# Encoder block: gated mixing, routed experts, per-layer embedding and row norms

A Trainium2 kernel in raw Bass, and a series of changes to it. Each change is traced through the code, then its result is given.

The kernel runs a transformer encoder block over 512 rows as a chain of blocks, in each of which every engine follows its own instruction stream and semaphores order them. Weights and activations are split into a high and a low part, and `product3` sums three matmuls per product in PSUM. `experts_block` loops over rounds of `CAP` token slots and 64 experts: the sync engine loads weights, the scalar and vector engines split them, the tensor engine multiplies, and Pool gathers and scatters rows. `Embedding` is the tail of that block: it projects `p`, loads the accumulated rows, gates them with a weight ring of four raw slots and four split slots, and normalises and stores four row tiles. Counts such as `gu_lo`, `lo_split`, `row_sum` and `normed` tell each engine how far the others have come.

## The inputs

The reference program's inputs, by name, type and shape:

~~~text
x: float32 [1, 512, 1024]
p: float32 [1, 1, 512, 256]
ln_in_g: float32 [1024]
ln_in_b: float32 [1024]
w_in: float32 [1, 1024, 4608]
sg_ln_g: float32 [1, 512]
sg_ln_b: float32 [1, 512]
sg_w_s: float32 [1, 4, 128, 128]
sg_b_s: float32 [1, 4, 128]
w_branch_a: float32 [1, 512, 1024]
w_branch_b: float32 [1, 512, 1024]
w_out: float32 [1, 1024, 1024]
ln1_g: float32 [1, 1024]
ln1_b: float32 [1, 1024]
router_w: float32 [1, 1024, 64]
router_bias: float32 [1, 64]
moe_w_gate: float32 [1, 64, 1024, 256]
moe_w_up: float32 [1, 64, 1024, 256]
moe_w_down: float32 [1, 64, 256, 1024]
sh_w_gate: float32 [1, 1024, 256]
sh_w_up: float32 [1, 1024, 256]
sh_w_down: float32 [1, 256, 1024]
ple_w_proj: float32 [1, 256, 1024]
ple_w_gate: float32 [1, 1024, 1024]
ln2_g: float32 [1, 1024]
ln2_b: float32 [1, 1024]
~~~

## The kernel

This version passes the check below. Parts that the changes do not touch are left out, as marked.

~~~python
from contextlib import ExitStack
import concourse.bass as bass
from concourse import mybir
P = 128
D = 1024
SEQ = 512
NT = SEQ // P
KD = D // P
SG = 512
SGG = 4
HEADS = 8
HD = 64
NE = 64
NGRP = 8
FF = 256
PLE = 256
LN_EPS = 1e-5
ALPHA = 2.0 ** 0.25
ROUTED_SCALE = 2.5
SLOTS = 96
FAR = 4096.0
HC = 2048
NSPLIT = 4
NRAW = 2
DENSE_PIECES = 26
# ... lines 26 to 30 left out
ALU = mybir.AluOpType
ACT = mybir.ActivationFunctionType
AX = mybir.AxisListType.X
KB = 1024
class Memory:
    def __init__(self, nc, base, cap):
        def at(name, shape, dtype, kib):
            return nc.alloc_sbuf_tensor_at(name, shape, dtype, offset=base + int(kib * KB))
# ... lines 39 to 124 left out
def make_constants(nc, m):
    with nc.semaphore("base_set") as base_set, nc.Block() as block:
        @block.gpsimd
        def _(pool):
            nc.gpsimd.memset(m.ident[:], 0.0).then_inc(base_set, 1)
            nc.gpsimd.memset(m.ident_bf[:], 0.0).then_inc(base_set, 1)
# ... lines 131 to 134 left out
            nc.gpsimd.memset(m.eps[:], LN_EPS)
            pool.wait_ge(base_set, 6)
            for eye in (m.ident, m.ident_bf):
                nc.gpsimd.affine_select(out=eye[:], in_=eye[:], compare_op=ALU.not_equal, fill=1.0, base=0,
# ... lines 139 to 147 left out
def deviation(nc, m, t):
    return nc.scalar.activation(m.rstd[:, t], m.mv[:, t, 1:2], ACT.Sqrt, bias=m.eps[:])
def scale_and_shift(nc, m, chained, t):
    chained(nc.vector.reciprocal(m.rstd[:, t], m.rstd[:, t]))
    return nc.vector.scalar_tensor_tensor(out=m.nmr[:, t], in0=m.mv[:, t, 0:1], scalar=-1.0, in1=m.rstd[:, t],
                                          op0=ALU.mult, op1=ALU.mult)
class NormSemaphores:
    def __init__(self, nc, ctx):
        def sem(name):
            return ctx.enter_context(nc.semaphore(f"norm_{name}"))
# ... lines 158 to 164 left out
class RowNorm:
    def __init__(self, nc, m, ps, s, banks=(0,)):
        self.nc, self.m, self.ps, self.s, self.banks = nc, m, ps, s, banks
        self.before = s.norms * NT
        self.affine_count = 32 * (s.norms + 1)
        s.norms += 1
    def load_affine(self, sp, gain, bias):
        sp.dma_start(self.m.ln_g[:], gain.partition_broadcast(P)).then_inc(self.s.affine_in, 16)
        sp.dma_start(self.m.ln_b[:], bias.partition_broadcast(P)).then_inc(self.s.affine_in, 16)
    def store(self, sp, t, rows):
        sp.wait_ge(self.s.normed, self.before + t + 1)
        sp.dma_start(rows[t * P:(t + 1) * P, :], self.m.x[:, t]).then_inc(self.s.rows_out, 16)
    def stored(self, sp):
        sp.wait_ge(self.s.rows_out, 16 * (self.before + NT))
    def chained(self, dve, ins):
        self.s.links += 1
        ins.then_inc(self.s.chain, 1)
        dve.wait_ge(self.s.chain, self.s.links)
    def statistics(self, dve, t):
        nc, m = self.nc, self.m
        nc.vector.bn_stats(m.stats[:, t, 0], m.x[:, t, 0:512])
        self.chained(dve, nc.vector.bn_stats(m.stats[:, t, 1], m.x[:, t, 512:D]))
        nc.vector.bn_aggr(m.mv[:, t], m.stats[:, t]).then_inc(self.s.moments, 1)
    def deviate(self, act, t):
        act.wait_ge(self.s.moments, self.before + t + 1)
        deviation(self.nc, self.m, t).then_inc(self.s.rooted, 1)
    def finish(self, dve, t):
        dve.wait_ge(self.s.rooted, self.before + t + 1)
        scale_and_shift(self.nc, self.m, lambda ins: self.chained(dve, ins), t).then_inc(self.s.stats_done, 1)
    def centre(self, act, t):
        m = self.m
        act.wait_ge(self.s.stats_done, self.before + t + 1)
        self.nc.scalar.activation(m.x[:, t], m.x[:, t], ACT.Identity, bias=m.nmr[:, t],
                                  scale=m.rstd[:, t]).then_inc(self.s.scaled, 1)
    def gain(self, dve, t):
        m = self.m
        if t == 0:
            dve.wait_ge(self.s.affine_in, self.affine_count)
        dve.wait_ge(self.s.scaled, self.before + t + 1)
        self.nc.vector.tensor_tensor(m.x[:, t], m.x[:, t], m.ln_g[:], ALU.mult).then_inc(self.s.gained, 1)
    def shift(self, eng, t, unit=None):
        m = self.m
        if t == 0:
            eng.wait_ge(self.s.affine_in, self.affine_count)
        eng.wait_ge(self.s.gained, self.before + t + 1)
        (unit or self.nc.gpsimd).tensor_tensor(m.x[:, t], m.x[:, t], m.ln_b[:], ALU.add).then_inc(self.s.normed, 1)
    def view(self, t):
        b = self.banks[t % len(self.banks)]
        return self.ps[:, b:b + 2].rearrange("p b (k n) -> p (b k) n", n=P)
    def turn(self, pe, t):
        b = self.banks[t % len(self.banks)]
        pe.wait_ge(self.s.normed, self.before + t + 1)
        if t >= len(self.banks):
            pe.wait_ge(self.s.lo_done, self.before + t + 1 - len(self.banks))
        for k in range(KD):
            last = self.nc.tensor.transpose(self.ps[:, b + k // 4, (k % 4) * P:(k % 4 + 1) * P],
                                            self.m.x[:, t, k::KD], self.m.ident[:])
        last.then_inc(self.s.turned, 1)
    def high_part(self, act, t):
        act.wait_ge(self.s.turned, self.before + t + 1)
        self.nc.scalar.activation(self.m.act_hi[:, :, t * P:(t + 1) * P], self.view(t),
                                  ACT.Copy).then_inc(self.s.hi_done, 1)
    def low_part(self, dve, t):
        m = self.m
        dve.wait_ge(self.s.hi_done, self.before + t + 1)
        self.nc.vector.tensor_tensor(m.act_lo[:, :, t * P:(t + 1) * P], self.view(t),
                                     m.act_hi[:, :, t * P:(t + 1) * P].bitcast(F32),
                                     ALU.subtract).then_inc(self.s.lo_done, 1)
def input_norm_block(nc, m, ps, s, a, h0, ring):
    norm = RowNorm(nc, m, ps, s, banks=(0, 2))
    with nc.Block() as block:
# ... lines 236 to 269 left out
        @block.gpsimd
        def _(pool):
            for t in range(NT):
                norm.shift(pool, t)
                if t in (1, 2):
                    ring.split_lo(pool, t - 1, nc.gpsimd)
        @block.tensor
        def _(pe):
            for t in range(NT):
                norm.turn(pe, t)
def dense_pieces(a):
    def columns(w, k, c, half):
        rows = k // 2
        return w.rearrange("(p k) n -> p k n", p=P)[:, half * rows:(half + 1) * rows, c * 512:(c + 1) * 512]
# ... lines 284 to 297 left out
class WeightRing:
    def __init__(self, nc, m, ctx, tag, pieces, raw):
        self.nc, self.m, self.pieces, self.raw = nc, m, pieces, raw
        self.slots = len(raw)
        self.loaded = [ctx.enter_context(nc.semaphore(f"{tag}_loaded{i}")) for i in range(self.slots)]
        self.hi_split = ctx.enter_context(nc.semaphore(f"{tag}_hi_split"))
        self.lo_split = ctx.enter_context(nc.semaphore(f"{tag}_lo_split"))
        self.freed = {}
    def load(self, sp, i):
        if i >= self.slots:
            sp.wait_ge(self.lo_split, i - self.slots + 1)
        dst = self.raw[i % self.slots].rearrange("p (k n) -> p k n", n=512)
        src = self.pieces[i]
        if not isinstance(src, tuple):
            sp.dma_start(dst, src).then_inc(self.loaded[i % self.slots], 16)
        else:
            sp.dma_start(dst[:, :, 0:FF], src[0]).then_inc(self.loaded[i % self.slots], 16)
            sp.dma_start(dst[:, :, FF:512], src[1]).then_inc(self.loaded[i % self.slots], 16)
    def loads_of(self, i):
        return 16 * sum(1 + isinstance(self.pieces[j], tuple) for j in range(i % self.slots, i + 1, self.slots))
    def split_hi(self, act, i):
        act.wait_ge(self.loaded[i % self.slots], self.loads_of(i))
        if i >= NSPLIT:
            act.wait_ge(*self.freed[i - NSPLIT])
        self.nc.scalar.activation(self.m.w_hi[:, i % NSPLIT], self.raw[i % self.slots],
                                  ACT.Copy).then_inc(self.hi_split, 1)
    def split_lo(self, eng, i, unit=None):
        eng.wait_ge(self.hi_split, i + 1)
        (unit or self.nc.vector).tensor_tensor(self.m.w_lo[:, i % NSPLIT], self.raw[i % self.slots],
                                     self.m.w_hi[:, i % NSPLIT].bitcast(F32),
                                     ALU.subtract).then_inc(self.lo_split, 1)
    def ready(self, pe, i):
        pe.wait_ge(self.lo_split, i + 1)
    def hi(self, i):
        return self.m.w_hi[:, i % NSPLIT].rearrange("p (k n) -> p k n", n=512)
    def lo(self, i):
        return self.m.w_lo[:, i % NSPLIT].rearrange("p (k n) -> p k n", n=512)
def product3(nc, out, x_hi, x_lo, w_hi, w_lo, first, last):
    nc.tensor.matmul(out, x_hi, w_hi, start=first, stop=False)
    nc.tensor.matmul(out, x_hi, w_lo, start=False, stop=False)
    return nc.tensor.matmul(out, x_lo, w_hi, start=False, stop=last)
def mix_block(nc, m, ps, a, ring):
    MAIN, SIDE, Z, TURN, YB = (0, 1), 2, (3, 4), (5, 6), 7
    NA = NT * HEADS
    with ExitStack() as ctx:
        def sem(name):
            return ctx.enter_context(nc.semaphore(f"mix_{name}"))
# ... lines 345 to 363 left out
        SPLIT_AFTER_STEP = {13: (14,), 15: (15,), 16: (16,), 29: (17,), 31: (18, 19)}
        SPLIT_AFTER_GATE = {10: (20,), 11: (21,), 12: (22,)}
        def width(s):
            return (s // HEADS + 1) * P
# ... lines 368 to 377 left out
        def _(pe):
            def unit_start(u):
                if u - 2 >= 8:
                    pe.wait_ge(copied, u - 2 - 8 + 1)
                elif u - 2 >= 0:
                    pe.wait_ge(gelu_out, u - 2 + 1)
# ... lines 384 to 477 left out
            def scores(s):
# ... lines 479 to 487 left out
                nc.tensor.matmul(ps[:, Z[s % 2], n - P:n], m.ident_bf[:], m.future_bf[:],
                                 start=False, stop=True).then_inc(z_ready, 1)
            def turn(s):
                pe.wait_ge(a_ready, s + 1)
                if s >= 2:
                    pe.wait_ge(aT_ready, s - 1)
                for c in range(width(s) // P):
                    last = nc.tensor.transpose(ps[:, TURN[s % 2], c * P:(c + 1) * P],
                                               m.sig_pos[:, s % 2, c * P:(c + 1) * P], m.ident[:])
                last.then_inc(a_turned, 1)
# ... lines 498 to 525 left out
        def turned_view(bank):
            return ps[:, bank].rearrange("p (k n) -> p k n", n=P)
# ... lines 528 to 554 left out
            def gate(g):
                act.wait_ge(gate_sum, g + 1)
                if g >= 2:
                    act.wait_ge(merged, g - 1)
                nc.scalar.activation(m.gate[:, g % 2], ps[:, MAIN[g % 2]], ACT.Sigmoid).then_inc(gate_ready, 1)
# ... lines 560 to 591 left out
            def chained(ins):
                done[0] += 1
                ins.then_inc(chain, 1)
                dve.wait_ge(chain, done[0])
# ... lines 596 to 615 left out
            def copy_out(u, dst):
                dve.wait_ge(projected, u + 1)
                nc.vector.tensor_copy(dst, ps[:, MAIN[u % 2]]).then_inc(copied, 1)
# ... lines 619 to 684 left out
def out_block(nc, m, ps, norm_semaphores, a, h0, h1, ring):
    MAIN, TURN = (4, 5), (0, 2)
    FIRST = DENSE_PIECES - 4
    with ExitStack() as ctx:
        def sem(name):
            return ctx.enter_context(nc.semaphore(f"out_{name}"))
        rows_in, turned, hi_done, lo_done = sem("rows_in"), sem("turned"), sem("hi_done"), sem("lo_done")
        summed, added = sem("summed"), sem("added")
        for half in range(2):
            ring.freed[FIRST + half], ring.freed[FIRST + 2 + half] = (summed, 2 * NT - 1), (summed, 2 * NT)
        norm = RowNorm(nc, m, ps, norm_semaphores, banks=(6,))
        block = ctx.enter_context(nc.Block())
        def turned_view(t):
            b = TURN[t % 2]
            return ps[:, b:b + 2].rearrange("p b (k n) -> p (b k) n", n=P)
# ... lines 700 to 712 left out
        def _(pe):
            def turn(t):
                if t >= 2:
                    pe.wait_ge(lo_done, t - 1)
                for k in range(KD):
                    last = nc.tensor.transpose(ps[:, TURN[t % 2] + k // 4, (k % 4) * P:(k % 4 + 1) * P],
                                               m.merged[:, t, k::KD], m.ident[:])
                last.then_inc(turned, 1)
# ... lines 721 to 744 left out
            def high_part(t):
                act.wait_ge(turned, t + 1)
                nc.scalar.activation(m.act_hi[:, :, t * P:(t + 1) * P], turned_view(t), ACT.Copy).then_inc(hi_done, 1)
# ... lines 748 to 764 left out
            def low_part(t):
                dve.wait_ge(hi_done, t + 1)
                nc.vector.tensor_tensor(m.act_lo[:, :, t * P:(t + 1) * P], turned_view(t),
                                        m.act_hi[:, :, t * P:(t + 1) * P].bitcast(F32),
                                        ALU.subtract).then_inc(lo_done, 1)
# ... lines 770 to 793 left out
        @block.gpsimd
        def _(pool):
            for t in range(NT):
                norm.shift(pool, t)
def routing_block(nc, m, ps, a, acc_dram, acc_odd_dram, ring):
    LOGIT, MAIN, TURN, SUM, POS, ALL = 0, (1, 2), 3, (4, 5), 6, 7
    with ExitStack() as ctx:
        def sem(name):
            return ctx.enter_context(nc.semaphore(f"route_{name}"))
        GU_PIECE = DENSE_PIECES
# ... lines 804 to 824 left out
        @block.gpsimd
        def _(pool):
            nc.gpsimd.memset(m.zero_rows[:], 0.0).then_inc(zeros, 1)
            for t in range(NT):
# ... lines 829 to 896 left out
            def chained(ins):
                done[0] += 1
                ins.then_inc(chain, 1)
                dve.wait_ge(chain, done[0])
# ... lines 901 to 968 left out
class Expert:
    def __init__(self, r, quad, q):
        quad, q = quad + q // 4, q % 4
        self.r, self.quad, self.q = r, quad, q
        self.e = 4 * quad + q
        self.b = q % 2
        self.it = r * NE + self.e
        self.turn4 = r * (NE // 4) + quad + 1
        self.turn2 = r * (NE // 2) + 2 * quad + q // 2 + 1
    def next(self, n):
        return Expert(self.r, self.quad, self.q + n)
def experts_block(nc, m, ps, a, h1, acc_dram, acc_odd_dram, CAP, embedding):
    GU, HT, XT, Y, TAGS = (0, 1), 2, 3, 5, 7
    LEAD = 2
    LEAD4 = 4
    ROUNDS = -(-SEQ // CAP)
    QUADS = NE // 4
    w_gate, w_up, w_down = a["moe_w_gate"][0], a["moe_w_up"][0], a["moe_w_down"][0]
    with ExitStack() as ctx:
        def sem(name):
            return ctx.enter_context(nc.semaphore(f"moe_{name}"))
        gu_in = [[sem(f"gu_in{b}{half}") for half in range(2)] for b in range(2)]
        dn_in = [sem(f"dn_in{b}") for b in range(2)]
        gu_hi, gu_lo, half_used = sem("gu_hi"), sem("gu_lo"), sem("half_used")
        dn_hi, dn_lo = sem("dn_hi"), sem("dn_lo")
        hot_ready, located, found, get_ready, put_ready = (sem("hot_ready"), sem("located"), sem("found"),
# ... lines 995 to 998 left out
        gu_sum, silu_out, h_ready = sem("gu_sum"), sem("silu_out"), sem("h_ready")
        h_turned, hT_hi, hT_lo, y_sum, y_ready = (sem("h_turned"), sem("hT_hi"), sem("hT_lo"), sem("y_sum"),
                                                  sem("y_ready"))
        cleared, passed = sem("cleared"), sem("passed")
        block = ctx.enter_context(nc.Block())
        peak = [None]
        embedding.begin()
        def rounds(eng, body):
            peak[0] = eng.value_load(m.peak_i[0:1, 0:1], min_val=0, max_val=SEQ)
            with eng.Fori(0, ROUNDS) as r:
                with eng.If(peak[0] > r * CAP):
                    body(r)
        def all_experts(eng, r, step):
            for q in range(4):
                step(Expert(r, 0, q), q)
            with eng.Fori(1, QUADS - 2) as quad:
                for q in range(4):
                    step(Expert(r, quad, q))
            for quad in (QUADS - 2, QUADS - 1):
                for q in range(4):
                    step(Expert(r, quad, q), 4 * (quad - QUADS) + q)
        def x_banks():
            return ps[:, XT:XT + 2, 0:4 * CAP]
        @block.sync
        def _(sp):
            def load_gate_up(x):
                for half in range(2):
                    sp.wait_ge(gu_lo, 2 * x.it + half - 4 + 1 + 2 * LEAD)
                    dst = m.gu_raw[:, 2 * x.b + half].rearrange("p (w n) -> p w n", w=2)
                    for w, src in enumerate((w_gate, w_up)):
                        rows = src[bass.ds(x.e, 1)].rearrange("o (p k) n -> p o (k n)", p=P)
                        sp.dma_start(dst[:, w:w + 1], rows[:, :, half * (HC // 2):(half + 1) * (HC // 2)]) \
                          .then_inc(gu_in[x.b][half], 16)
            def load_down(x):
                sp.wait_ge(dn_lo, x.it - 2 + 1 + LEAD)
                sp.dma_start(m.dn_raw[:, x.b:x.b + 1],
                             w_down[bass.ds(x.e, 1)].rearrange("o (p j) n -> p o (j n)", p=P)) \
                  .then_inc(dn_in[x.b], 16)
            def body(r):
                load_gate_up(Expert(r, 0, 0))
                load_gate_up(Expert(r, 0, 1))
                def step(x, at=0):
                    load_down(x)
                    if at not in (-1, -2):
                        load_gate_up(x.next(2))
                all_experts(sp, r, step)
                with sp.If(peak[0] <= (r + 1) * CAP):
                    sp.wait_ge(gu_lo, 2 * ((r + 1) * NE) + 2 * LEAD)
                    embedding.load_p(sp)
                    sp.wait_ge(y_sum, (r + 1) * NE - 1 + LEAD)
                    embedding.load_weights(sp)
            rounds(sp, body)
            embedding.sync(sp)
        @block.tensor
        def _(pe):
            pe.sem_inc(half_used, LEAD)
            pe.sem_inc(gu_sum, LEAD)
            pe.sem_inc(y_sum, LEAD)
            pe.sem_inc(x_turned, LEAD4)
            def locate(x):
                pe.wait_ge(hot_ready, x.it + 1)
                pe.wait_ge(found, x.it + LEAD)
                for t in range(NT):
                    last = nc.tensor.matmul(ps[0:CAP, TAGS, 0:6], m.onehot[:, x.b, t],
                                            m.tags[:, t, bass.ds(x.e, 1), :].rearrange("p o c -> p (o c)"),
                                            start=(t == 0), stop=(t == NT - 1))
                last.then_inc(located, 1)
            def turn_x(x):
                pe.wait_ge(got[x.q], 16 * x.turn4)
                pe.wait_ge(x_lo, x.it + LEAD)
                for k in range(KD):
                    last = nc.tensor.transpose(ps[:, XT + k // 4, (k % 4) * CAP:(k % 4 + 1) * CAP],
                                               m.xg[x.q][0:CAP, k::KD], m.ident[0:CAP, 0:CAP])
                last.then_inc(x_turned, 1)
            def gate_up(x, half):
                pe.wait_ge(gu_lo, 2 * x.it + half + 1 + 2 * LEAD)
                if half == 0:
                    pe.wait_ge(x_lo, x.it + 1 + LEAD)
# ... lines 1077 to 1086 left out
            def turn_h(x):
                pe.wait_ge(h_ready, x.it + 1 + LEAD)
                pe.wait_ge(hT_lo, x.it + LEAD)
                for j in range(2):
                    last = nc.tensor.transpose(ps[:, HT, j * CAP:(j + 1) * CAP], m.h[0:CAP, x.b, j::2],
                                               m.ident[0:CAP, 0:CAP])
                last.then_inc(h_turned, 1)
            def down(x):
# ... lines 1095 to 1097 left out
                for c in range(2):
                    for j in range(2):
                        rows, cols = slice(j * CAP, (j + 1) * CAP), slice(j * D + c * 512, j * D + (c + 1) * 512)
                        last = product3(nc, ps[0:CAP, Y + c], m.hT_hi[:, x.b, rows], m.hT_lo[:, x.b, rows],
                                        m.dn_hi[:, x.b, cols], m.dn_lo[:, x.b, cols], j == 0, j == 1)
                last.then_inc(y_sum, 1)
            def body(r):
                for q in range(4):
                    locate(Expert(r, 0, q))
                turn_x(Expert(r, 0, 0))
                def step(x, at=99):
                    if at != 0:
# ... lines 1110 to 1118 left out
                all_experts(pe, r, step)
                turn_h(Expert(r, QUADS - 1, 3))
                down(Expert(r, QUADS - 1, 3))
            rounds(pe, body)
            embedding.tensor(pe)
        @block.scalar
        def _(act):
            def split(x, half):
                act.wait_ge(gu_in[x.b][half], 32 * x.turn2)
                act.wait_ge(gu_sum if half else half_used, x.it - 2 + 1 + LEAD)
                nc.scalar.activation(m.w_hi[:, 2 * x.b + half], m.gu_raw[:, 2 * x.b + half],
                                     ACT.Copy).then_inc(gu_hi, 1)
            def split_down(x):
                act.wait_ge(dn_in[x.b], 16 * x.turn2)
                act.wait_ge(y_sum, x.it - 2 + 1 + LEAD)
                nc.scalar.activation(m.dn_hi[:, x.b], m.dn_raw[:, x.b], ACT.Copy).then_inc(dn_hi, 1)
            def split_x(x):
                act.wait_ge(x_turned, x.it + 1 + LEAD4)
                nc.scalar.activation(m.xgT_hi[:, x.b].rearrange("p (c n) -> p c n", c=2), x_banks(),
                                     ACT.Copy).then_inc(x_hi, 1)
            def silu(x):
                act.wait_ge(gu_sum, x.it + 1 + LEAD)
                nc.scalar.activation(m.silu[0:CAP, x.b], ps[0:CAP, GU[x.b], 0:FF], ACT.Silu).then_inc(silu_out, 1)
            def split_hT(x):
                act.wait_ge(h_turned, x.it + 1)
                nc.scalar.activation(m.hT_hi[:, x.b], ps[:, HT, 0:2 * CAP], ACT.Copy).then_inc(hT_hi, 1)
            def scale_y(x):
                act.wait_ge(y_sum, x.it + 1 + LEAD)
                act.wait_ge(put[x.b], 16 * x.turn2)
                nc.scalar.activation(m.y[x.b][0:CAP].rearrange("p (c n) -> p c n", n=512), ps[0:CAP, Y:Y + 2],
                                     ACT.Copy,
                                     scale=m.found[0:CAP, bass.ds(x.e, 1), 1:2].rearrange("p o c -> p (o c)")) \
                  .then_inc(y_ready, 1)
            def body(r):
# ... lines 1153 to 1170 left out
                split_hT(Expert(r, QUADS - 1, 3))
                scale_y(Expert(r, QUADS - 1, 3))
            act.sem_inc(y_ready, LEAD)
            rounds(act, body)
            embedding.scalar(act)
        @block.vector
        def _(dve):
            def one_hot(x):
                dve.wait_ge(located, x.it - 1 + LEAD)
                nc.vector.tensor_tensor(m.onehot[:, x.b],
                                        m.slots[:, bass.ds(x.r * CAP, CAP)].unsqueeze(1).to_broadcast([P, NT, CAP]),
                                        m.slot_of[:, :, bass.ds(x.e, 1)].to_broadcast([P, NT, CAP]),
                                        ALU.is_equal).then_inc(hot_ready, 1)
            def find(x):
# ... lines 1185 to 1190 left out
                nc.vector.tensor_scalar(m.get_idx[x.q][0:CAP],
                                        m.found[0:CAP, bass.ds(x.e, 1), 0:1].rearrange("p o c -> p (o c)"),
                                        FAR, None, ALU.add).then_inc(get_ready, 1)
            def put_list(x):
                dve.wait_ge(put[x.b], 16 * x.turn2)
                nc.vector.tensor_scalar(m.put_idx[x.b][0:CAP],
                                        m.found[0:CAP, bass.ds(x.e, 1), 0:1].rearrange("p o c -> p (o c)"),
                                        FAR, None, ALU.add).then_inc(put_ready, 1)
            def split(x, half):
                dve.wait_ge(gu_hi, 2 * x.it + half + 1)
                nc.vector.tensor_tensor(m.w_lo[:, 2 * x.b + half], m.gu_raw[:, 2 * x.b + half],
                                        m.w_hi[:, 2 * x.b + half].bitcast(F32), ALU.subtract).then_inc(gu_lo, 1)
            def split_down(x):
                dve.wait_ge(dn_hi, x.it + 1)
                nc.vector.tensor_tensor(m.dn_lo[:, x.b], m.dn_raw[:, x.b], m.dn_hi[:, x.b].bitcast(F32),
                                        ALU.subtract).then_inc(dn_lo, 1)
            def split_x(x):
                dve.wait_ge(x_hi, x.it + 1)
                nc.vector.tensor_tensor(m.xgT_lo[:, x.b].rearrange("p (c n) -> p c n", c=2), x_banks(),
                                        m.xgT_hi[:, x.b].bitcast(F32).rearrange("p (c n) -> p c n", c=2),
                                        ALU.subtract).then_inc(x_lo, 1)
            def times_up(x):
                dve.wait_ge(silu_out, x.it + 1)
                nc.vector.tensor_tensor(m.h[0:CAP, x.b], m.silu[0:CAP, x.b], ps[0:CAP, GU[x.b], FF:2 * FF],
                                        ALU.mult).then_inc(h_ready, 1)
            def split_hT(x):
                dve.wait_ge(hT_hi, x.it + 1)
                nc.vector.tensor_tensor(m.hT_lo[:, x.b], ps[:, HT, 0:2 * CAP], m.hT_hi[:, x.b].bitcast(F32),
                                        ALU.subtract).then_inc(hT_lo, 1)
            def body(r):
                one_hot(Expert(r, 0, 0))
                for q in range(4):
                    one_hot(Expert(r, 0, q + 1))
                    find(Expert(r, 0, q))
                split(Expert(r, 0, 0), 0)
                split(Expert(r, 0, 0), 1)
                split_x(Expert(r, 0, 0))
                def step(x, at=99):
                    if at != 0:
                        split_hT(x.next(-1))
                        split_down(x.next(-1))
                    if at != -1:
                        split(x.next(1), 0)
                    if not -4 <= at <= -1:
                        find(x.next(4))
                    if at != -1:
                        split(x.next(1), 1)
                    else:
                        split_down(x)
                    times_up(x)
                    if at != -1:
                        split_x(x.next(1))
                        put_list(x)
                    if not -5 <= at <= -1:
                        one_hot(x.next(5))
                all_experts(dve, r, step)
                split_hT(Expert(r, QUADS - 1, 3))
                put_list(Expert(r, QUADS - 1, 3))
            dve.sem_inc(found, LEAD)
            dve.sem_inc(x_lo, LEAD)
            dve.sem_inc(h_ready, LEAD)
            dve.sem_inc(gu_lo, 2 * LEAD)
            dve.sem_inc(dn_lo, LEAD)
            dve.sem_inc(hT_lo, LEAD)
            dve.sem_inc(located, LEAD)
            rounds(dve, body)
            embedding.vector(dve)
        @block.gpsimd
        def _(pool):
            last_token = pool.to_reg(SEQ - 1)
            for b in range(2):
                nc.gpsimd.dma_start(m.y[b][0:1], h1[b:b + 1]).then_inc(put[b], 16)
            for q in range(4):
                nc.gpsimd.memset(m.xg[q][:], 0.0).then_inc(cleared, 1)
            def gather(x):
                pool.wait_ge(get_ready, x.it + 1)
                pool.wait_ge(x_turned, x.it - 4 + 1 + LEAD4)
                pool.sem_inc(passed, 1)
                pool.wait_ge(cleared, 4)
                nc.gpsimd.indirect_dma_start(out=m.xg[x.q][0:CAP], out_offset=None, in_=h1,
                                             in_offset=bass.IndirectOffsetOnAxis(ap=m.get_idx[x.q][0:CAP], axis=0),
                                             bounds_check=last_token, oob_is_err=False).then_inc(got[x.q], 16)
            def scatter(x):
                pool.wait_ge(y_ready, x.it + 1 + LEAD)
                pool.wait_ge(put_ready, x.it + 1)
                pool.wait_ge(put[x.b], 16 * x.turn2)
                pool.sem_inc(passed, 1)
                pool.wait_ge(cleared, 4)
                nc.gpsimd.indirect_dma_start(out=(acc_dram, acc_odd_dram)[x.b],
                                             out_offset=bass.IndirectOffsetOnAxis(ap=m.put_idx[x.b][0:CAP], axis=0),
                                             in_=m.y[x.b][0:CAP], in_offset=None, bounds_check=last_token,
                                             oob_is_err=False, compute_op=ALU.add).then_inc(put[x.b], 16)
            def body(r):
                for q in range(4):
                    gather(Expert(r, 0, q))
                def step(x, at=99):
                    if not -4 <= at <= -1:
                        gather(x.next(4))
                    if at != 0:
                        scatter(x.next(-1))
                all_experts(pool, r, step)
                scatter(Expert(r, QUADS - 1, 3))
                for b in range(2):
                    pool.wait_ge(put[b], 16 * ((r + 1) * (NE // 2) + 1))
            rounds(pool, body)
            embedding.gpsimd(pool)
class Embedding:
    MAIN, TURN, PT = (0, 1), (3, 5), (2, 7)
    def __init__(self, nc, m, ps, ctx, norm_semaphores, a, acc_dram, acc_odd_dram, out):
        def sem(name):
            return ctx.enter_context(nc.semaphore(f"ple_{name}"))
        self.nc, self.m, self.ps, self.a, self.norm_semaphores = nc, m, ps, a, norm_semaphores
        self.acc, self.out = (acc_dram, acc_odd_dram), out
        w = a["ple_w_gate"][0].rearrange("(p k) n -> p k n", p=P)
        self.ring = WeightRing(nc, m, ctx, "ple", [w[:, 4 * half:4 * half + 4, c * 512:(c + 1) * 512]
                                                   for c in range(2) for half in range(2)], m.ple_raw)
        self.p_in, self.pw_in, self.scattered = sem("p_in"), sem("pw_in"), sem("scattered")
        self.rows_in = [sem(f"rows_in{t}") for t in range(NT)]
        self.p_turned, self.pT_ready, self.p_sum, self.p_out = sem("p_turned"), sem("pT_ready"), sem("p_sum"), sem("p_out")
        self.row_sum, self.turned, self.hi_done, self.lo_done = (sem("row_sum"), sem("turned"), sem("hi_done"),
                                                                 sem("lo_done"))
        self.summed, self.gate_ready, self.gate_used, self.added = (sem("summed"), sem("gate_ready"),
                                                                    sem("gate_used"), sem("added"))
    def begin(self):
        self.norm = RowNorm(self.nc, self.m, self.ps, self.norm_semaphores)
    def turned_view(self, t):
        b = self.TURN[t % 2]
        return self.ps[:, b:b + 2].rearrange("p b (k n) -> p (b k) n", n=P)
    def load_p(self, sp):
        m, a = self.m, self.a
        sp.dma_start(m.p[:], a["p"][0, 0].rearrange("(t p) d -> p t d", p=P)).then_inc(self.p_in, 16)
        sp.dma_start(m.p_w[:], a["ple_w_proj"][0].rearrange("(p j) n -> p (j n)", p=P)).then_inc(self.pw_in, 16)
    def load_weights(self, sp):
        self.ring.load(sp, 0)
        self.ring.load(sp, 1)
    def sync(self, sp):
        m = self.m
        sp.wait_ge(self.scattered, 1)
        for t in range(NT):
            sp.dma_start(m.x[:, t], self.acc[0][t * P:(t + 1) * P, :]).then_inc(self.rows_in[t], 16)
            sp.dma_start(m.x_odd[t // 2][:, t % 2], self.acc[1][t * P:(t + 1) * P, :]).then_inc(self.rows_in[t], 16)
            if t == 1:
                self.ring.load(sp, 2)
                self.ring.load(sp, 3)
        self.norm.load_affine(sp, self.a["ln2_g"][0], self.a["ln2_b"][0])
        for t in range(NT):
            self.norm.store(sp, t, self.out)
        self.norm.stored(sp)
    def gpsimd(self, pool):
        nc, m = self.nc, self.m
        pool.sem_inc(self.scattered, 1)
        self.ring.split_lo(pool, 0, nc.gpsimd)
        for t in range(NT):
            pool.wait_ge(self.rows_in[t], 32)
            nc.gpsimd.tensor_tensor(m.x[:, t], m.x[:, t], m.x_odd[t // 2][:, t % 2], ALU.add).then_inc(self.row_sum, 1)
        for t in range(NT - 1):
            self.norm.shift(pool, t)
    def tensor(self, pe):
        nc, m, ps, ring, MAIN = self.nc, self.m, self.ps, self.ring, self.MAIN
        def turn(t):
            pe.wait_ge(self.row_sum, t + 1)
            if t >= 2:
                pe.wait_ge(self.lo_done, t - 1)
            b = self.TURN[t % 2]
            for k in range(KD):
                last = nc.tensor.transpose(ps[:, b + k // 4, (k % 4) * P:(k % 4 + 1) * P], m.x[:, t, k::KD], m.ident[:])
            last.then_inc(self.turned, 1)
        pe.wait_ge(self.p_in, 16)
        for t in range(NT):
            if t >= 2:
                pe.wait_ge(self.pT_ready, t - 1)
            for j in range(2):
                last = nc.tensor.transpose(ps[:, self.PT[t % 2], j * P:(j + 1) * P], m.p[:, t, j::2], m.ident[:])
            last.then_inc(self.p_turned, 1)
        pe.wait_ge(self.pw_in, 16)
        for u in range(2 * NT):
            t, c = divmod(u, 2)
            if c == 0:
                pe.wait_ge(self.pT_ready, t + 1)
            if u >= 2:
                pe.wait_ge(self.p_out, u - 1)
            for j in range(2):
                last = nc.tensor.matmul(ps[:, MAIN[c]], m.pT[:, j, t * P:(t + 1) * P],
                                        m.p_w[:, j * D + c * 512:j * D + (c + 1) * 512],
                                        start=(j == 0), stop=(j == 1))
            last.then_inc(self.p_sum, 1)
            if u == 5:
                turn(0)
        turn(1)
        for u in range(2 * NT):
            t, c = divmod(u, 2)
            if u < 2:
                pe.wait_ge(self.p_out, 2 * NT - 1 + u)
            else:
                pe.wait_ge(self.gate_ready, u - 1)
            if c == 0:
                pe.wait_ge(self.lo_done, t + 1)
            for kk in range(KD):
                i = 2 * c + kk // 4
                if t == 0 and kk % 4 == 0:
                    ring.ready(pe, i)
                last = product3(nc, ps[:, MAIN[c]], m.act_hi[:, kk, t * P:(t + 1) * P],
                                m.act_lo[:, kk, t * P:(t + 1) * P], ring.hi(i)[:, kk % 4],
                                ring.lo(i)[:, kk % 4], kk == 0, kk == KD - 1)
            last.then_inc(self.summed, 1)
            if c == 1 and t + 2 < NT:
                turn(t + 2)
    def scalar(self, act):
        nc, m, ps, ring = self.nc, self.m, self.ps, self.ring
        def high_part(t):
            act.wait_ge(self.turned, t + 1)
            nc.scalar.activation(m.act_hi[:, :, t * P:(t + 1) * P], self.turned_view(t),
                                 ACT.Copy).then_inc(self.hi_done, 1)
        for t in range(NT):
            act.wait_ge(self.p_turned, t + 1)
            nc.scalar.activation(m.pT[:, :, t * P:(t + 1) * P],
                                 ps[:, self.PT[t % 2], 0:2 * P].rearrange("p (j n) -> p j n", n=P),
                                 ACT.Copy).then_inc(self.pT_ready, 1)
        ring.split_hi(act, 0)
        ring.split_hi(act, 1)
        high_part(0)
        high_part(1)
        ring.split_hi(act, 2)
        ring.split_hi(act, 3)
        for t in range(NT):
            for u in (2 * t, 2 * t + 1):
                act.wait_ge(self.summed, u + 1)
                if u >= 2:
                    act.wait_ge(self.added, u - 1)
                nc.scalar.activation(m.gate_out[:, u % 2], ps[:, self.MAIN[u % 2]],
                                     ACT.Sigmoid).then_inc(self.gate_ready, 1)
            if t + 2 < NT:
                high_part(t + 2)
            self.norm.deviate(act, t)
            self.norm.centre(act, t)
    def vector(self, dve):
        nc, m, ps, ring = self.nc, self.m, self.ps, self.ring
        def low_part(t):
            dve.wait_ge(self.hi_done, t + 1)
            nc.vector.tensor_tensor(m.act_lo[:, :, t * P:(t + 1) * P], self.turned_view(t),
                                    m.act_hi[:, :, t * P:(t + 1) * P].bitcast(F32),
                                    ALU.subtract).then_inc(self.lo_done, 1)
        for t in range(NT):
            for c in range(2):
                dve.wait_ge(self.p_sum, 2 * t + c + 1)
                nc.vector.tensor_copy(m.pp[:, t, c * 512:(c + 1) * 512], ps[:, self.MAIN[c]]).then_inc(self.p_out, 1)
            if t == 2:
                dve.wait_ge(ring.lo_split, 1)
                ring.split_lo(dve, 1)
        low_part(0)
        ring.split_lo(dve, 2)
        low_part(1)
        ring.split_lo(dve, 3)
        for t in range(NT):
            for c in range(2):
                u = 2 * t + c
                cols = slice(c * 512, (c + 1) * 512)
                dve.wait_ge(self.gate_ready, u + 1)
                nc.vector.tensor_tensor(m.gate_out[:, c], m.gate_out[:, c], m.pp[:, t, cols],
                                        ALU.mult).then_inc(self.gate_used, 1)
                dve.wait_ge(self.gate_used, u + 1)
                nc.vector.tensor_tensor(m.x[:, t, cols], m.x[:, t, cols], m.gate_out[:, c],
                                        ALU.add).then_inc(self.added, 1)
            dve.wait_ge(self.added, 2 * t + 2)
            self.norm.statistics(dve, t)
            if t + 2 < NT:
                low_part(t + 2)
            self.norm.finish(dve, t)
            self.norm.gain(dve, t)
        dve.wait_ge(self.norm_semaphores.normed, self.norm.before + NT - 1)
        self.norm.shift(dve, NT - 1, nc.vector)
def encoder_block(nc, a, out, CAP=SLOTS):
    h0 = nc.dram_tensor("h0_rows", [SEQ, D], F32, kind="Internal").ap()
    h1 = nc.dram_tensor("h1_rows", [SEQ, D], F32, kind="Internal").ap()
    acc_dram = nc.dram_tensor("residual_rows", [SEQ, D], F32, kind="Internal").ap()
    acc_odd_dram = nc.dram_tensor("odd_rows", [SEQ, D], F32, kind="Internal").ap()
    m = Memory(nc, (nc.sbuf_base + 31) // 32 * 32, CAP)
    with ExitStack() as ctx:
        ps = ctx.enter_context(nc.psum_tensor("ps", [P, 8, 512], F32))
        norm = NormSemaphores(nc, ctx)
        ring = WeightRing(nc, m, ctx, "dense", dense_pieces(a), [m.raw[:, i] for i in range(NRAW)])
        embedding = Embedding(nc, m, ps, ctx, norm, a, acc_dram, acc_odd_dram, out[0])
        make_constants(nc, m)
        input_norm_block(nc, m, ps, norm, a, h0, ring)
        mix_block(nc, m, ps, a, ring)
        out_block(nc, m, ps, norm, a, h0, h1, ring)
        routing_block(nc, m, ps, a, acc_dram, acc_odd_dram, ring)
        experts_block(nc, m, ps, a, h1, acc_dram, acc_odd_dram, CAP, embedding)
_INS = ["x", "p", "ln_in_g", "ln_in_b", "w_in", "sg_ln_g", "sg_ln_b", "sg_w_s", "sg_b_s", "w_branch_a", "w_branch_b",
        "w_out", "ln1_g", "ln1_b", "router_w", "router_bias", "moe_w_gate", "moe_w_up", "moe_w_down", "sh_w_gate",
        "sh_w_up", "sh_w_down", "ple_w_proj", "ple_w_gate", "ln2_g", "ln2_b"]
def kernel(**inputs):
# ... lines 1483 to 1488 left out
    for name in _INS:
        v = _np.ascontiguousarray(inputs[name])
        arrays[f"in_{name}"] = v
        args[name] = nc.dram_tensor(f"in_{name}", v.shape, _mybir.dt.from_np(v.dtype), kind="ExternalInput").ap()
    out = nc.dram_tensor("out_h", [1, SEQ, D], F32, kind="ExternalOutput").ap()
# ... lines 1494 to 1497 left out
~~~

## The check

Each version is built for the chip and then run in the instruction-level simulator with its race detector on. The run must end, and the outputs must be finite and agree with the reference within bounds. A version can fail by a data race (a PSUM bank conflict among them), a semaphore race, a deadlock, NaN or inf, wrong values, a read of memory that it has not written, or a refusal by the build. The simulator fills memory that was never written with NaN and refuses most reads of bytes that still belong to an earlier tile.

## Change 1, to the kernel above

~~~diff
--- before.py
+++ after.py
@@ -1042,11 +1042,9 @@
                     if at not in (-1, -2):
                         load_gate_up(x.next(2))
                 all_experts(sp, r, step)
+                sp.wait_ge(gu_lo, 2 * ((r + 1) * NE) + 2 * LEAD)
                 with sp.If(peak[0] <= (r + 1) * CAP):
-                    sp.wait_ge(gu_lo, 2 * ((r + 1) * NE) + 2 * LEAD)
-                    embedding.load_p(sp)
-                    sp.wait_ge(y_sum, (r + 1) * NE - 1 + LEAD)
-                    embedding.load_weights(sp)
+                    embedding.load_early(sp)
             rounds(sp, body)
             embedding.sync(sp)
         @block.tensor
@@ -1240,12 +1238,11 @@
                     times_up(x)
                     if at != -1:
                         split_x(x.next(1))
-                        put_list(x)
+                    put_list(x)
                     if not -5 <= at <= -1:
                         one_hot(x.next(5))
                 all_experts(dve, r, step)
                 split_hT(Expert(r, QUADS - 1, 3))
-                put_list(Expert(r, QUADS - 1, 3))
             dve.sem_inc(found, LEAD)
             dve.sem_inc(x_lo, LEAD)
             dve.sem_inc(h_ready, LEAD)
@@ -1316,11 +1313,10 @@
     def turned_view(self, t):
         b = self.TURN[t % 2]
         return self.ps[:, b:b + 2].rearrange("p b (k n) -> p (b k) n", n=P)
-    def load_p(self, sp):
+    def load_early(self, sp):
         m, a = self.m, self.a
         sp.dma_start(m.p[:], a["p"][0, 0].rearrange("(t p) d -> p t d", p=P)).then_inc(self.p_in, 16)
         sp.dma_start(m.p_w[:], a["ple_w_proj"][0].rearrange("(p j) n -> p (j n)", p=P)).then_inc(self.pw_in, 16)
-    def load_weights(self, sp):
         self.ring.load(sp, 0)
         self.ring.load(sp, 1)
     def sync(self, sp):
@@ -1329,9 +1325,8 @@
         for t in range(NT):
             sp.dma_start(m.x[:, t], self.acc[0][t * P:(t + 1) * P, :]).then_inc(self.rows_in[t], 16)
             sp.dma_start(m.x_odd[t // 2][:, t % 2], self.acc[1][t * P:(t + 1) * P, :]).then_inc(self.rows_in[t], 16)
-            if t == 1:
-                self.ring.load(sp, 2)
-                self.ring.load(sp, 3)
+            if t < 2:
+                self.ring.load(sp, t + 2)
         self.norm.load_affine(sp, self.a["ln2_g"][0], self.a["ln2_b"][0])
         for t in range(NT):
             self.norm.store(sp, t, self.out)
@@ -1339,7 +1334,6 @@
     def gpsimd(self, pool):
         nc, m = self.nc, self.m
         pool.sem_inc(self.scattered, 1)
-        self.ring.split_lo(pool, 0, nc.gpsimd)
         for t in range(NT):
             pool.wait_ge(self.rows_in[t], 32)
             nc.gpsimd.tensor_tensor(m.x[:, t], m.x[:, t], m.x_odd[t // 2][:, t % 2], ALU.add).then_inc(self.row_sum, 1)
@@ -1374,8 +1368,7 @@
                                         m.p_w[:, j * D + c * 512:j * D + (c + 1) * 512],
                                         start=(j == 0), stop=(j == 1))
             last.then_inc(self.p_sum, 1)
-            if u == 5:
-                turn(0)
+        turn(0)
         turn(1)
         for u in range(2 * NT):
             t, c = divmod(u, 2)
@@ -1409,8 +1402,8 @@
         ring.split_hi(act, 0)
         ring.split_hi(act, 1)
         high_part(0)
+        ring.split_hi(act, 2)
         high_part(1)
-        ring.split_hi(act, 2)
         ring.split_hi(act, 3)
         for t in range(NT):
             for u in (2 * t, 2 * t + 1):
@@ -1434,9 +1427,8 @@
             for c in range(2):
                 dve.wait_ge(self.p_sum, 2 * t + c + 1)
                 nc.vector.tensor_copy(m.pp[:, t, c * 512:(c + 1) * 512], ps[:, self.MAIN[c]]).then_inc(self.p_out, 1)
-            if t == 2:
-                dve.wait_ge(ring.lo_split, 1)
-                ring.split_lo(dve, 1)
+            if t % 2:
+                ring.split_lo(dve, t // 2)
         low_part(0)
         ring.split_lo(dve, 2)
         low_part(1)
@@ -1457,7 +1449,6 @@
                 low_part(t + 2)
             self.norm.finish(dve, t)
             self.norm.gain(dve, t)
-        dve.wait_ge(self.norm_semaphores.normed, self.norm.before + NT - 1)
         self.norm.shift(dve, NT - 1, nc.vector)
 def encoder_block(nc, a, out, CAP=SLOTS):
     h0 = nc.dram_tensor("h0_rows", [SEQ, D], F32, kind="Internal").ap()
~~~

The tail's weight loads drop their `y_sum` wait, the `gu_lo` wait leaves the `If`, the vector engine takes every `split_lo`, `put_list`, `turn(0)` and ring steps move, and the `normed` wait before the last `shift` goes. Two things are to be checked: whether `load_early` overwrites only bytes whose readers `gu_lo` covers, and whether each `normed` count that `store` awaits implies that its rows are shifted.

The wait `sp.wait_ge(gu_lo, 2 * ((r + 1) * NE) + 2 * LEAD)` asks for 128(r + 1) + 4. The vector engine supplies 4 up front and 128 per round, and each of its splits first waits for the scalar engine's `gu_hi`. Both readers of `m.gu_raw` are therefore finished before any DMA of `load_early`. What decides lies in the tail.

There, four shifts add one each to the same `normed`. Pool shifts tiles 0, 1 and 2; the vector engine shifts tile 3. `store` waits for `self.before + t + 1`, so tile 0 needs a single increment, from whichever engine comes first.

Pool's `shift(pool, 0)` waits only for `affine_in`, which `gain(dve, 0)` awaits too, and for `gained`, which the vector engine itself raises, and the vector engine goes on through `gain(dve, 3)` without waiting for any shift of Pool's. With the `normed` wait gone it can finish `shift(dve, NT - 1, nc.vector)` while Pool is still on tile 0. That increment meets `store(0)`, whose DMA then reads `m.x[:, 0]` before `ln_b` is added. On a chip too, wrong rows could go out.

Verdict: it fails with a semaphore race.

Result: the version failed with a semaphore race.

~~~text
SemaphoreRace: DVE (I-7116) increments semaphore 111:norm_normed from 11 to 12 and is not ordered after SP (I-4027)'s wait for it >= 9, which can be met by Pool (I-7505) (incremented it to 9) and also by this update: on hardware the wait may pass after either.
~~~

## Change 2, to the kernel above

~~~diff
--- before.py
+++ after.py
@@ -1329,9 +1329,8 @@
         for t in range(NT):
             sp.dma_start(m.x[:, t], self.acc[0][t * P:(t + 1) * P, :]).then_inc(self.rows_in[t], 16)
             sp.dma_start(m.x_odd[t // 2][:, t % 2], self.acc[1][t * P:(t + 1) * P, :]).then_inc(self.rows_in[t], 16)
-            if t == 1:
-                self.ring.load(sp, 2)
-                self.ring.load(sp, 3)
+            if t < 2:
+                self.ring.load(sp, t + 2)
         self.norm.load_affine(sp, self.a["ln2_g"][0], self.a["ln2_b"][0])
         for t in range(NT):
             self.norm.store(sp, t, self.out)
~~~

The sync engine loads ring piece 2 after the row loads of tile 0 and piece 3 after those of tile 1, instead of both after tile 1. Two things are to be checked: whether either load waits for a `lo_split` count that needs the row tiles queued behind it, and whether the `ple_raw` slot it writes still has a reader.

`ring.load(sp, 2)`, now with tiles 1 to 3 behind it, waits for no `lo_split` count: the ring has four raw slots, and `load` waits only if `i >= self.slots`. Pool raises `lo_split` to 1 in `self.ring.split_lo(pool, 0, nc.gpsimd)`, ahead of its first row addition. That needs `hi_split` 1 from the scalar engine, which comes after four `pT` copies and before `high_part(0)`; piece 0 was loaded by `load_weights`. `ring.load(sp, 3)`, with tiles 2 and 3 behind it, waits for none either. The vector engine raises `lo_split` to 2 at t = 2, after `p_sum` 6. Unit 5 raises `p_sum` to 6 before the tensor engine meets `turn(0)`, and `split_hi(act, 1)` also precedes `high_part(0)`. Neither count needs a row tile.

For the slots, piece 2 goes to slot 2 and piece 3 to slot 3. `split_lo` waits for `hi_split` at `i + 1`, so its increment follows the scalar engine's read as well as its own. The vector engine issues `split_lo(dve, 1)` only after `dve.wait_ge(ring.lo_split, 1)`, so count 1 means piece 0 and count 2 means both. No slot is loaded twice, and both loads still stand behind `sp.wait_ge(self.scattered, 1)`.

Verdict: it passes the check.

Result: the version passed the check.

## Change 3, to the kernel above

~~~diff
--- before.py
+++ after.py
@@ -1374,8 +1374,7 @@
                                         m.p_w[:, j * D + c * 512:j * D + (c + 1) * 512],
                                         start=(j == 0), stop=(j == 1))
             last.then_inc(self.p_sum, 1)
-            if u == 5:
-                turn(0)
+        turn(0)
         turn(1)
         for u in range(2 * NT):
             t, c = divmod(u, 2)
~~~

The tensor engine issues `turn(0)` after all eight units of the `p` projection rather than after unit 5. Two things are to be checked: whether projection units 6 and 7 can finish without anything that waits on `turned`, and whether the PSUM banks that `turn(0)` writes have no pending reader or writer at its new place.

Unit 6 waits for `pT_ready` at 4 and `p_out` at 5, unit 7 for `p_out` at 6. The scalar engine makes its four `pT` copies before `high_part(0)`, the first wait on `turned`. The vector engine makes copies 5 and 6 at t = 2, before its `lo_split` wait. For copies 7 and 8 it must pass that wait and split piece 1; Pool splits piece 0 ahead of its row additions, and `split_hi(act, 0)` and `split_hi(act, 1)` also stand before `high_part(0)`. Nothing up to unit 7 waits on `turned`, so the loop ends and `turn(0)` then needs only `row_sum` 1, from tile 0's rows.

`TURN[0]` is 3, so `turn(0)` writes banks 3 and 4. Units 6 and 7 write banks 0 and 1, and the `p` transposes used 2 and 7. The experts' reads of banks 3 and 4 end with `split_x`, whose `x_lo` the tensor engine awaits in `gate_up`, in its own earlier stream. The next readers, `high_part(0)` and `low_part(0)`, follow `turned` and `hi_done`, and `turn(2)` reuses the banks only after `lo_done` 1.

Verdict: it passes the check.

Result: the version passed the check.
